# A change to a kernel

A Trainium2 kernel in Tile. Each change is traced through the code before it is run; then its result is given, and at the end why.

## The inputs

From the reference program:

~~~python
D_MODEL = 1024
BATCH = 1
SEQ = 256
DEPTH = 1
PLE_DIM = 256
EPS = 1e-6
FOX_HEADS = 8
FOX_HEAD_DIM = 64
FOX_BLOCK = 128
FOX_WIDTH = FOX_HEADS * FOX_HEAD_DIM
GDN_HEADS = 4
GDN_HEAD_DIM = 128
GDN_CONV = 4
GDN_CHUNK = 64
GDN_WIDTH = GDN_HEADS * GDN_HEAD_DIM
N_GROUPS = 4
EXPERTS_PER_GROUP = 8
N_EXPERTS = N_GROUPS * EXPERTS_PER_GROUP
TOP_K_IN_GROUP = 2
EXPERT_FF = 256
IN_SPLITS = (FOX_WIDTH, FOX_WIDTH, FOX_WIDTH, FOX_HEADS, 3 * GDN_WIDTH, GDN_HEADS, GDN_HEADS, GDN_WIDTH, D_MODEL, D_MODEL)
IN_WIDTH = 3 * FOX_WIDTH + FOX_HEADS + 4 * GDN_WIDTH + 2 * GDN_HEADS + 2 * D_MODEL
kernel_name = 'hybrid_fox_gdn_hmoe_block'
_drawn_inputs = setup_inputs
def setup_inputs(seed: int = 0) -> dict:
    key = jax.random.key(seed)
    ks = jax.random.split(key, 24)
    f32 = jnp.float32
    L = DEPTH
    def nrm(k, shape, fan_in):
        return jax.random.normal(k, shape, f32) * fan_in ** -0.5
    def gain(k, shape):
        return 1.0 + 0.02 * jax.random.normal(k, shape, f32)
    dt = jnp.exp(jax.random.uniform(ks[7], (L, GDN_HEADS), f32, minval=math.log(1e-3), maxval=math.log(1e-1)))
    return {
        'x': jax.random.normal(ks[0], (BATCH, SEQ, D_MODEL), f32),
        'p': jax.random.normal(ks[1], (L, BATCH, SEQ, PLE_DIM), f32),
        'g_mix': gain(ks[2], (L, D_MODEL)),
        'w_in': nrm(ks[3], (L, D_MODEL, IN_WIDTH), D_MODEL),
        'b_forget': jax.random.uniform(ks[4], (L, FOX_HEADS), f32, minval=1.0, maxval=6.0),
        'conv_w': nrm(ks[5], (L, GDN_CONV, 3 * GDN_WIDTH), GDN_CONV),
        'a_log': jnp.log(jax.random.uniform(ks[6], (L, GDN_HEADS), f32, minval=1.0, maxval=16.0)),
        'dt_bias': dt + jnp.log(-jnp.expm1(-dt)),
        'g_onorm': gain(ks[8], (L, GDN_HEAD_DIM)),
        'w_o_fox': nrm(ks[9], (L, FOX_WIDTH, D_MODEL), FOX_WIDTH),
        'w_o_delta': nrm(ks[10], (L, GDN_WIDTH, D_MODEL), GDN_WIDTH),
        'w_out': nrm(ks[11], (L, D_MODEL, D_MODEL), D_MODEL),
        'g_ffn': gain(ks[12], (L, D_MODEL)),
        'w_group': nrm(ks[13], (L, D_MODEL, N_GROUPS), D_MODEL),
        'b_group': 0.01 * jax.random.normal(ks[14], (L, N_GROUPS), f32),
        'w_router': nrm(ks[15], (L, D_MODEL, N_EXPERTS), D_MODEL),
        'b_router': 0.01 * jax.random.normal(ks[16], (L, N_EXPERTS), f32),
        'w_gate': nrm(ks[17], (L, N_EXPERTS, D_MODEL, EXPERT_FF), D_MODEL),
        'w_up': nrm(ks[18], (L, N_EXPERTS, D_MODEL, EXPERT_FF), D_MODEL),
        'w_down': nrm(ks[19], (L, N_EXPERTS, EXPERT_FF, D_MODEL), EXPERT_FF),
        'g_ple': gain(ks[20], (L, D_MODEL)),
        'w_ple_gate': nrm(ks[21], (L, D_MODEL, D_MODEL), D_MODEL),
        'w_ple_proj': nrm(ks[22], (L, PLE_DIM, D_MODEL), PLE_DIM),
        'g_final': gain(ks[23], (D_MODEL,)),
    }
def setup_inputs(seed=0):
    import zlib
    import numpy as np
    out = dict(_drawn_inputs(seed))
    spreads = {}
    factors = {'g_onorm': 4.485,
     'b_group': 15.056,
     'b_router': 3.624,
     'g_ple': 61.006,
     'g_final': 8.428,
     'g_ffn': 3.518}
    for name, (base, spread) in spreads.items():
        noise = np.random.default_rng([zlib.crc32(name.encode()), seed]).standard_normal(out[name].shape)
        drawn = base * np.exp(spread * noise) if base else spread * noise
        out[name] = __import__('jax').numpy.asarray(drawn.astype(out[name].dtype))
    for name, factor in factors.items():
        out[name] = (out[name] * factor).astype(out[name].dtype)
    return out
~~~

## The kernel

This version passes the check below. Parts that the changes do not touch are left out, as marked.

~~~python
import concourse.bass as bass
import concourse.tile as tile
from concourse import mybir
import math
from contextlib import ExitStack
F32 = mybir.dt.float32
F32R = mybir.dt.float32r
BF = mybir.dt.bfloat16
I32 = mybir.dt.int32
AF = mybir.ActivationFunctionType
OP = mybir.AluOpType
AX = mybir.AxisListType
# ... lines 13 to 16 left out
T = 256
E = 32
CAP = 64
NSTAY = 7
UNITS = [[0, 1, 2, 3], [4, 5], [6, 7]] + [list(range(e, e + 4)) for e in range(8, E, 4)]
NU = len(UNITS)
WPG = (7, "g")
UE, UL = NU - 2, NU - 1
FEW = 16
# ... lines 26 to 34 left out
def _cols(spec):
    at, n = {}, 0
    for name, w in spec:
        at[name] = (n, n + w)
# ... lines 39 to 45 left out
class Timed:
    def __init__(self, plan, key, eng):
        self.plan, self.key, self.eng = plan, key, eng
# ... lines 49 to 54 left out
    def cost(self, op, a):
# ... lines 56 to 66 left out
        fixed, each = {"S": (0.08, 0.00083), "V": (0.13, 0.00104), "G": (0.15, 0.0025)}[self.key]
# ... lines 68 to 74 left out
        self.at = self.end = 0.0
        self.told, self.runs = {}, []
        self.scale, self.bias = {}, 0.0
        self.P, self.S, self.V, self.G = (Timed(self, k, e) for k, e in zip("PSVG", (nc.tensor, nc.scalar, nc.vector,
                                                                                      nc.gpsimd)))
# ... lines 80 to 85 left out
    def tell(self, name, at=None):
        self.told.setdefault(name, []).append(self.end if at is None else at)
    def after(self, name, n=1):
        return lambda: 0.0 if n <= 0 else self.told[name][n - 1] if len(self.told.get(name, ())) >= n else None
    def add(self, gen, dense=False):
        r = [self.end, None, gen, dense]
        if dense:
            self.runs.append(r)
        else:
            self.runs.insert(sum(not q[3] for q in self.runs), r)
# ... lines 96 to 114 left out
class Ring:
    def __init__(self, nc, plan, queue):
        self.nc, self.plan, self.queue, self.free, self.here, self.cap = nc, plan, list(queue), [], {}, 0
        self.index, self.pieces, self.more = None, None, {}
    def add(self, pool, tag, first, last, kept=0):
        self.free += [(pool, f"{tag}{i}", self.plan.end) for i in range(first, last)]
        self.cap += last - first - kept
        self.pump()
    def take(self, dtype):
        pool, tag, at = self.free.pop(0)
# ... lines 125 to 128 left out
    def pump(self):
        while self.queue:
# ... lines 131 to 136 left out
            else:
                t, slot, at = self.take(F32)
            i = E + k
            if j is not None:
                a, b = (c * D // 2 for c in j)
                self.rows(t[:, a:b], src, self.pieces[j][:, i - FIRST:i - FIRST + 1])
                at = self.more[name, j] = self.plan.load(at, (b - a) * 512)
                if j[0]:
                    continue
            else:
# ... lines 147 to 154 left out
                at = self.plan.load(at, 1 << 20)
# ... lines 156 to 169 left out
        self.plan, self.ring, self.cap, self.ready, self.held = plan, ring, cap, {}, 0
# ... lines 171 to 214 left out
    def there(self, name, j, part=1):
# ... lines 216 to 221 left out
def hybrid_block(tc, x, p_t, w_in, w_o_fox, w_o_delta, w_out, w_gate, w_up, w_down, w_ple_gate,
                 w_ple_proj, g_final, keep_in, mix_in, out, dbg=None):
    nc = tc.nc
    plan = Plan(nc)
    V, S, P, G = plan.V, plan.S, plan.P, plan.G
    tell, after = plan.tell, plan.after
# ... lines 228 to 233 left out
    keep = outer.enter_context(tc.tile_pool(name="keep", bufs=1))
    ring_a = outer.enter_context(tc.tile_pool(name="ring_a", bufs=1))
    NA, NQ, NB, NS = 8, 4, 5, 3
# ... lines 237 to 287 left out
    ma = mixa.enter_context(tc.tile_pool(name="ma", bufs=1, side="right"))
# ... lines 289 to 296 left out
    def K(name):
        a, b = KEEP[name]
        return kp[:, a:b]
    ident = K("ident")
# ... lines 301 to 403 left out
        G.tensor_tensor(lo, w, hi.bitcast(F32), op=OP.subtract)
# ... lines 405 to 423 left out
    slots = [ring_a.tile([128, 2048], F32, name=f"rq{i}") for i in range(NQ)]
# ... lines 425 to 454 left out
        V.tensor_tensor(e12, e12, a12, op=OP.min)
# ... lines 456 to 460 left out
        V.tensor_scalar(u12, e12, 1.0, None, op0=OP.add)
        V.tensor_scalar(beta, beta, 1.0, None, op0=OP.add)
        V.reciprocal(beta, beta)
        V.tensor_scalar(bh, beta, 0.5, None, op0=OP.mult)
# ... lines 465 to 468 left out
        V.tensor_tensor(v12, v12, u12, op=OP.mult)
        yield
        V.tensor_tensor(l12, l12, v12, op=OP.subtract)
        V.scalar_tensor_tensor(l12, a12, 0.0, l12, op0=OP.max, op1=OP.add)
# ... lines 473 to 496 left out
        V.tensor_scalar(causal, K("before"), -BIG, None, op0=OP.mult)
        yield
        tell("qk", plan.end + 2.0)
        V.tensor_tensor(bw, bw, beta, op=OP.mult)
# ... lines 501 to 504 left out
        P.matmul(ps, hi, aH, start=first, stop=False)
        P.matmul(ps, hi, aL, start=False, stop=False)
        P.matmul(ps, lo, aH, start=False, stop=last)
# ... lines 508 to 529 left out
    def conv_evac(dst, base):
        def f(c, ps):
# ... lines 532 to 540 left out
            th = ma.tile([128, T], F32, name="cvt", bufs=2)
# ... lines 542 to 568 left out
        pt = ps_t("nv")
# ... lines 570 to 581 left out
    def dz_evac(c, ps):
        th = ma.tile([128, T], F32, name="cvt", bufs=2)
        S.activation(th, ps, AF.Tanh, scale=0.5)
# ... lines 585 to 590 left out
    def gdn(c):
# ... lines 592 to 632 left out
        S.activation(dt_, dt_, AF.Exp, scale=-1.0)
        yield from until("conv4", 4)
        pt = transposes(kT[:, :, cs])
# ... lines 636 to 645 left out
        pt = transposes(ym)
# ... lines 647 to 649 left out
        pg = gp()
# ... lines 651 to 671 left out
        V.tensor_tensor(x32, ident32.to_broadcast([128, 4, 32]), b32, op=OP.subtract)
# ... lines 673 to 719 left out
        pc = gp()
# ... lines 721 to 725 left out
        if c == 1:
# ... lines 727 to 730 left out
            wt = dm
# ... lines 732 to 734 left out
        pt = transposes(vT[:, :, cs])
# ... lines 736 to 767 left out
        pt = transposes(qT[:, :, cs])
# ... lines 769 to 780 left out
        V.tensor_tensor(dt_, pi, dt_, op=OP.mult)
# ... lines 782 to 797 left out
        pt = transposes(ot)
# ... lines 799 to 807 left out
    def fox(h2):
# ... lines 809 to 819 left out
        def top(ps):
            m = ma.tile([128, 6], F32, name="fmx", bufs=2)
            V.tensor_reduce(m[:, 0:1], ps[:, 0:128], axis=AX.X, op=OP.max, negate=True)
            V.tensor_reduce(m[:, 1:2], ps[:, 128:384], axis=AX.X, op=OP.max, negate=True)
            return m
        def expo(ps, m):
            p = ma.tile([128, 384], F32, name="fpr", bufs=2)
# ... lines 827 to 833 left out
        def turn(p):
            ps = ps_t("fx")
            for i in range(3):
                P.transpose(ps[:, i * 128:(i + 1) * 128], p[:, i * 128:(i + 1) * 128], ident)
            return ps
        def back(ps):
            t = ma.tile([128, 384], F32, name="fpt", bufs=2)
# ... lines 841 to 853 left out
        a = turn(pa)
# ... lines 855 to 857 left out
        b = turn(pb)
# ... lines 859 to 861 left out
        py = ps_t("fx")
        for j in range(2):
            for o in range(2):
                h = 2 * h2 + o
                v = fv[:, j, h * 64:(h + 1) * 64]
                ro = slice(o * 64, (o + 1) * 64)
                p = (ta, tb)[o]
                if j == 0:
                    P.matmul(py[ro, 0:256], v, p[:, 0:256], start=True, stop=False, skip_group_check=True)
                else:
                    P.matmul(py[ro, 128:256], v, p[:, 256:384], start=False, stop=True, skip_group_check=True)
# ... lines 873 to 878 left out
    def more():
# ... lines 880 to 882 left out
        yield after("slots", 2)
# ... lines 884 to 888 left out
    def o_proj(name, aH, aL, evac):
        for i in range(2):
            for j in range(2):
                for c in range(2):
# ... lines 893 to 895 left out
                    cc = slice(c * 128, (c + 1) * 128)
# ... lines 897 to 920 left out
    plan.HOP = 0.6
# ... lines 922 to 929 left out
    mr = outer.enter_context(tc.tile_pool(name="mr", bufs=1, side="right"))
# ... lines 931 to 935 left out
    psp = pps.enter_context(tc.tile_pool(name="psp2", bufs=1, space=PSUM))
    acc = [[ps_t(f"sum{t}{n}") for n in range(2)] for t in range(2)]
    BUFS.update(mm=2)
    count.update(mm=0, pm=0)
    plan.told.pop("mm")
    def fuse_delta(c, ps):
# ... lines 942 to 947 left out
        S.activation(mH, m, AF.Copy, scale=0.5)
        yield
        V.scalar_tensor_tensor(mL, m, 0.5, mH.bitcast(F32), op0=OP.mult, op1=OP.subtract)
        merged.append((mH, mL))
# ... lines 952 to 956 left out
    wrt = K("w_rt").rearrange("p (k c) -> p k c", k=8)
    h2T = tf.rearrange("p h t -> p (h t)").rearrange("p (t k q) -> p t k q", t=2, k=8)
    def out_proj():
        for k, ts in [(k, (0, 1)) for k in range(5)] + [(k, (t,)) for t in range(2) for k in range(5, 8)]:
# ... lines 961 to 964 left out
            for t in ts:
                tt = slice(t * 128, (t + 1) * 128)
# ... lines 967 to 984 left out
    def residual(t):
        for n in range(2):
            yield after(f"acc{t}", n + 1)
            s = slice(n * 512, (n + 1) * 512)
# ... lines 989 to 992 left out
        if t == 0:
            G.tensor_copy(xH[:, 0], parted(0))
# ... lines 995 to 1001 left out
    def lows(t, h):
        k = slice(4 * h, 4 * h + 4)
        V.tensor_tensor(xL[:, t, k], parted(t)[:, k], xH[:, t, k].bitcast(F32), op=OP.subtract)
    def squares(t, n):
        S.activation(dzs[:, 2 * n:2 * n + 2, :].rearrange("p k q -> p (k q)"), xt[:, t, n * 512:(n + 1) * 512],
                     AF.Square, scale=1.0 / 32, accum_out=st2[:, t, n:n + 1])
# ... lines 1008 to 1013 left out
    gr = keep.tile([128, 2, E, 2], F32, name="gr")
    before, first = K("before"), K("first")
# ... lines 1016 to 1026 left out
    def turned(t, n):
        pt = ps_t("mm")
        for kk in range(4):
            P.transpose(pt[:, kk * 128:(kk + 1) * 128], xt[:, t, (4 * n + kk) * 128:(4 * n + kk + 1) * 128], ident)
# ... lines 1031 to 1035 left out
    def last_tile():
# ... lines 1037 to 1050 left out
        for i in range(2):
            m = 128 // len(UNITS[i])
            for o, e in enumerate(UNITS[i]):
                S.activation(d[:, 128 * i + o * m:128 * i + (o + 1) * m], K("slots")[:, 0:m], AF.Square, scale=-1.0,
                             bias=rk[:, 0, e:e + 1])
        S.activation(g0[:, 0].rearrange("p a s -> p (a s)"), d, AF.Relu, scale=-1.0, bias=ones[:, 0:1])
# ... lines 1057 to 1061 left out
            gather(0, k)
        yield from route(1)
        rank(1)
        lows(1, 0)
        for k in range(4, 8):
            gather(0, k)
        places(1)
        yield
# ... lines 1070 to 1076 stand in the diff
    def gather(t, k):
        if t == 0 and k % 2 == 0:
            xb.append(ps_t(f"sum{k // 4}{k // 2 % 2}"))
        for part in (xH, xL):
            P.matmul(xb[k // 2][:, k % 2 * 256:k % 2 * 256 + 256], part[:, t, k, :], g0[:, t].rearrange("p a s -> p (a s)"),
                     start=t == 0 and k % 2 == 0 and part is xH,
                     stop=t == 1 and part is xL, skip_group_check=True)
    def route(t):
        yield after(f"rstd{t}")
        V.scalar_tensor_tensor(lg[:, t, :], pl[t][:, 0:36], st2[:, t, 3:4], K("b_rt"), op0=OP.mult, op1=OP.add)
        g, m, e = g4[:, t], sc[:, t], el[:, t]
        V.tensor_reduce(m[:, 0:1], lg[:, t, 0:4], axis=AX.X, op=OP.max)
        yield
        V.scalar_tensor_tensor(g, lg[:, t, 0:4], m[:, 0:1], K("lead"), op0=OP.is_ge, op1=OP.mult)
        V.tensor_reduce(m[:, 1:2], g, axis=AX.X, op=OP.max)
# ... lines 1092 to 1114 left out
    plan.add(out_proj(), dense=True)
    for t in range(2):
        plan.add(residual(t))
    plan.add(ffn_norm(0))
    plan.add(last_tile())
    G.tensor_tensor(wrt, wrt, K("g_rt")[:, :, None].to_broadcast([128, 8, 36]), op=OP.mult)
    plan.HOP = 0.15
    plan.run()
    dump("x2", xt.rearrange("p t d -> p (t d)"))
    dump("lg", lg.rearrange("p t c -> p (t c)"))
    mixb.close()
# ... lines 1126 to 1132 stand in the diff
    def turn():
        count["ga"] += 1
        return after("ga", count["ga"] - 1)
    total = [[None, None], [None, None]]
    def add_x2():
# ... lines 1138 to 1143 stand in the diff
                            xL[:, t].bitcast(F32).rearrange("p k q -> p q k"), op=OP.add)
            yield
        tell("x2in")
    def weights():
        yield after("X0", 8)
        V.tensor_scalar(sc[:, :, 0:1], m8[:, :, 0:1], -1.0, None, op0=OP.mult)
        V.tensor_reduce(sc[:, :, 1:2], lg[:, :, 0:4], axis=AX.X, op=OP.max, negate=True)
        yield
# ... lines 1152 to 1155 left out
        V.tensor_tensor(tmp, tmp, sel, op=OP.mult)
        V.tensor_reduce(sc[:, :, 3:4], tmp, axis=AX.X, op=OP.add)
# ... lines 1158 to 1162 left out
        V.tensor_tensor(gr[:, :, :, 1], tmp, sc[:, :, 4:5].to_broadcast([128, 2, E]), op=OP.mult)
        V.tensor_scalar(gr[:, :, :, 0], r.to_broadcast([128, 2, E]), 0.5, None, op0=OP.mult)
        tell("weights")
        yield
    so = mo.tile([32, 36], F32, name="so")
    perm = mo.tile([32, E], F32, name="perm")
    rkp = K("before")[:, 0:2 * E].rearrange("p (t e) -> p t e", t=2)
    grp = mo.tile([128, 2, E, 2], F32, name="grp")
# ... lines 1171 to 1173 left out
    idx = mo.tile([128, E], I32, name="idx")
    late = E - FIRST
    late_slots = K("before")[:, 2 * E:2 * E + 32]
    idp = {j: mo.tile([128, late], I32, name=f"idp{j[0]}{j[1]}") for j in dict.fromkeys(PIECES + HALVES)}
    rowf = mo.tile([128, late], F32, name="rowf")
    def order_experts():
        yield after("sel", 2)
        pt = ps_t("dn")
# ... lines 1182 to 1186 left out
        keys, key, at = so[:, 0:32], so[:, 32:33], so[:, 33:34]
        V.scalar_tensor_tensor(key, pt[0:32, 32:33], 64.0, K("base")[0:32, 32:33], op0=OP.mult, op1=OP.add)
        V.scalar_tensor_tensor(keys, pt[0:32, 0:32], 64.0, K("base")[0:32, 0:32], op0=OP.mult, op1=OP.add)
        V.tensor_scalar(keys, keys, key, None, op0=OP.is_gt)
        V.tensor_reduce(at, keys, axis=AX.X, op=OP.add)
        V.tensor_scalar(perm, K("places")[0:32, 0:32], at, None, op0=OP.is_equal)
        yield
        pt = ps_t("dn")
        P.matmul(pt[:, 0:32], K("places")[0:32, 32:33].to_broadcast([32, 128]), perm, start=True, stop=True)
        yield
        V.tensor_scalar(idx, pt[:, 0:32], K("places")[:, 33:34], None, op0=OP.add)
        tell("idx")
        V.tensor_scalar(rowf, pt[:, E - late:E], K("places")[:, 33:34], None, op0=OP.add)
# ... lines 1200 to 1203 left out
        yield from permute(rk, rkp, K("w_rt")[0:32, 0:256])
        tell("rkp")
# ... lines 1206 to 1208 left out
        r = mo.tile([128, 2, 128], F32, name="hidT").rearrange("p k s -> p (k s)")[0:32]
        yield from permute(gr[:, :, :, 1], grp[:, :, :, 1], r)
        V.tensor_copy(grp[:, :, :, 0], gr[:, :, :, 0])
        tell("grp")
        x = so[:, 0:1]
        V.tensor_scalar(x, at, -5.5, None, op0=OP.add)
        V.tensor_tensor(x, x, x, op=OP.mult)
        V.tensor_scalar(so[:, 34:35], x, 4.0, 32.0, op0=OP.is_lt, op1=OP.mult)
        V.tensor_scalar(so[:, 35:36], at, UNITS[UE][0] - 0.5, float(FEW - 32), op0=OP.is_gt, op1=OP.mult)
        V.tensor_tensor(so[:, 34:35], so[:, 34:35], so[:, 35:36], op=OP.add)
        yield
        pt = ps_t("sum00")
        P.matmul(pt[:, 0:32], so[:, 34:35].to_broadcast([32, 128]), ident[0:32, 0:32], start=True, stop=True)
# ... lines 1222 to 1224 left out
        V.tensor_reduce(big[:, 0:1], rko.rearrange("p t e -> p (t e)"), axis=AX.X, op=OP.max)
        yield
        pt = ps_t("sum00")
        P.transpose(pt[0:1, 0:128], big[:, 0:1], ident)
        yield
        V.tensor_reduce(big[0:1, 1:2], pt[0:1, 0:128], axis=AX.X, op=OP.max)
# ... lines 1231 to 1233 left out
    def permute(src, dst, r):
        pt = ps_t("sum01")
        for t in range(2):
            P.transpose(pt[0:32, t * 128:(t + 1) * 128], src[:, t], ident)
        yield
        S.copy(r, pt[0:32, 0:256])
        yield
        for t in range(2):
            P.matmul(pt[:, 256 + t * 32:288 + t * 32], r[:, t * 128:(t + 1) * 128], perm, start=True, stop=True)
        yield
        V.tensor_copy(dst, pt[:, 256:320].rearrange("p (t e) -> p t e", t=2))
# ... lines 1245 to 1265 stand in the diff
            elif i:
                one_hot(g[:, t], ranks[:, t], UNITS[2 * i] + UNITS[2 * i + 1])
            else:
                for u in us:
                    one_hot(g[:, t, u:u + 1], ranks[:, t], UNITS[u])
        if i == 0:
            lows(1, 1)
# ... lines 1273 to 1279 stand in the diff
                    yield turn()
                    pt = ps_t("ga")
# ... lines 1282 to 1293 stand in the diff
                    plan.add(features_of(i, (k - 1, k), X, xb[k // 2]))
                if k < 7:
                    continue
            yield
# ... lines 1298 to 1312 stand in the diff
        yield
    def features_of(i, ks, X, pt):
        pt = pt.rearrange("p (k a s) -> p k a s", k=len(ks), s=128)
        for kk, k in enumerate(ks):
            S.activation(X[:, :, k], pt[:, kk], AF.Copy, scale=K("g_ffn")[:, k:k + 1])
            tell(f"X{i}")
        if i:
            tell("ga")
        yield
# ... lines 1322 to 1328 stand in the diff
                names = [f"{nm}{e}" for e in u]
                yield ring.there(*names)
                yield after("hd", i * j)
                yield after("zl", 2 * (i - 1 - UE))
                w = [ring.get(n).rearrange("p (k f) -> p k f", k=8) for n in names]
# ... lines 1334 to 1342 stand in the diff
                if j == 0:
                    tell("gate")
                    plan.add(silu(i, pg[0]))
            tell("gu")
# ... lines 1347 to 1372 stand in the diff
        tell("ga")
        PR[i] = c
        tell("rows")
        yield
# ... lines 1377 to 1383 stand in the diff
        g = K("w_rt")[:, 0:256].rearrange("p (t c) -> p t c", t=2)
        for t in range(2):
            V.tensor_tensor(g[:, t].rearrange("p (a o s) -> p a o s", a=2, o=4),
                            K("slots")[:, None, None, 0:FEW].to_broadcast([128, 2, 4, FEW]),
                            rkp[:, t, None, UNITS[i][0]:UNITS[i][-1] + 1, None].to_broadcast([128, 2, 4, FEW]), op=OP.is_equal)
        yield
        yield turn()
        pc = ps_t("ga")[:, 0:256]
        for t in range(2):
# ... lines 1393 to 1399 stand in the diff
        yield
    using = []
    def hidden(i, pg):
        u = UNITS[i]
        m = 128 // len(u)
        yield after("rows", i + 1)
        yield after("th", i + 1)
        yield after("hT", i)
        yield after("rkp")
# ... lines 1409 to 1415 stand in the diff
        pt = ps_t("ga")[:, 0:256]
        for k in range(2):
            P.transpose(pt[:, k * 128:(k + 1) * 128], hd.rearrange("p (q k) -> p k q", k=2)[:, k], ident)
        using.pop()
        yield
        yield after("grp")
        hT = mo.tile([128, 2, 128], F32, name="hidT")
        S.copy(hT.rearrange("p k s -> p (k s)"), pt)
# ... lines 1424 to 1433 left out
        for n in range(2):
            if u[0] >= FIRST:
                yield ring.arrived(HALVES[n], *names)
            if i < UE:
                yield after("y", 2 * i + n)
                py = ps_t("dn")
            else:
                yield after("zl", 2 * (i - UE))
                yield (turn() if n else after("y", 2 * i))
                py = ps_t(("dn", "ga")[n])
            for k in range(2):
                for o in range(len(u)):
                    P.matmul(py[o * m:(o + 1) * m, :].rearrange("p (q d) -> p q d", q=2), hT[:, k, o * m:(o + 1) * m],
                             w[o][:, 2 * n:2 * n + 2, k, :], start=k == 0, stop=k == 1, skip_group_check=True)
            plan.add((parts if i < UE else late_parts)(i, n, py))
# ... lines 1449 to 1451 left out
    def parts(i, n, py):
        yield after("cb", 2 * (2 * i + n))
        if i == 0:
            yield after("flag")
            for t in range(2):
                total[t][n] = ps_t(f"sum{t}{n}")
        yH, yL = (mo.tile([128, 512], F32R, name=a) for a in ("yH", "yL"))
        S.copy(yH, py)
        yield
        V.tensor_tensor(yL, py, yH.bitcast(F32), op=OP.subtract)
        tell("y")
        yield
        for t in range(2):
            for y in (yH, yL):
                P.matmul(total[t][n], PR[i][:, t * 128:(t + 1) * 128], y, start=i == 0 and y is yH, stop=i == UE - 1 and y is yL)
            tell("cb")
            if i == UE - 1:
                tell(f"done{t}")
        yield
    def overflow():
        (flat, s1, _), (parts_, s2, _) = ring.take(F32), ring.take(F32R)
        def part(a, n):
            return flat[:, a:a + n]
        X = part(0, 512).rearrange("p (k s) -> p k s", k=8)
        w, tt_, rg, hT = part(512, 512), part(1024, 512), part(1536, 6).rearrange("p (t c) -> p t c", t=2), part(1664, 128)
        wt, oh, prod = part(1792, 2), part(1800, 64).rearrange("p (t e) -> p t e", t=2), part(1864, 64).rearrange("p (t e) -> p t e", t=2)
        g, c, yH, yL = parts_[:, 0:128], parts_[:, 256:512], parts_[:, 512:768], parts_[:, 768:1024]
        n = nc.values_load(flag[0:1, 0:1], min_val=0, max_val=1)
        with tc.If(n > 0):
            V.memset(big[:, 0:1], 1.0)
            V.tensor_copy(rg[:, :, 1:2], gr[:, :, 0, 0:1])
            with tc.For_i(0, E) as e:
# ... lines 1484 to 1486 left out
                for i, src in ((0, rko), (2, gr[:, :, :, 1])):
                    V.tensor_tensor(prod, src, oh, op=OP.mult)
                    V.tensor_reduce(rg[:, :, i:i + 1], prod, axis=AX.X, op=OP.add)
                with tc.For_i(0, T // 64):
                    for t in range(2):
                        V.tensor_scalar(g[:, t * 64:(t + 1) * 64], K("slots"), rg[:, t, 0:1], None, op0=OP.is_equal)
                    V.tensor_scalar(rg[:, :, 0:1], rg[:, :, 0:1], -64.0, None, op0=OP.add)
                    for k in range(8):
# ... lines 1495 to 1500 left out
                        S.activation(X[:, k, :], pt[:, 0:64], AF.Copy, scale=K("g_ffn")[:, k:k + 1])
                    pc = ps_t("ga")
                    for t in range(2):
                        P.transpose(pc[0:64, t * 128:(t + 1) * 128], g[:, t * 64:(t + 1) * 64].bitcast(F32), ident)
                    S.copy(c[0:64], pc[0:64, 0:T])
# ... lines 1506 to 1508 left out
                    V.tensor_copy(wt[0:64], pt[0:64, 0:2])
                    pt = ps_t("ga")
                    pg = [pt[:, 0:256], pt[:, 256:512]]
                    for j, ww in enumerate((w_gate, w_up)):
                        for kc in range(4):
# ... lines 1514 to 1516 left out
                            for k in range(2):
                                P.matmul(pg[j][0:64], X[:, 2 * kc + k, :], wv[:, k, :], start=kc == 0 and k == 0,
                                         stop=kc == 3 and k == 1)
                    th, hd = tt_[0:64, 0:256], tt_[0:64, 256:512]
                    S.activation(th, pg[0][0:64], AF.Tanh, scale=wt[0:64, 0:1])
                    V.scalar_tensor_tensor(th, th, 1.0, pg[0][0:64], op0=OP.add, op1=OP.mult)
                    V.scalar_tensor_tensor(hd, th, wt[0:64, 1:2], pg[1][0:64], op0=OP.mult, op1=OP.mult)
                    pt = ps_t("ga")
                    for k in range(2):
                        P.transpose(pt[:, k * 64:(k + 1) * 64], hd.rearrange("p (q k) -> p k q", k=2)[:, k], ident[0:64, 0:64])
                    S.copy(hT, pt[:, 0:128])
                    for n_ in range(4):
# ... lines 1529 to 1536 left out
                        for t in range(2):
                            for y in (yH, yL):
                                P.matmul(total[t][n_ // 2][:, (n_ % 2) * 256:(n_ % 2 + 1) * 256],
                                         c[0:64, t * 128:(t + 1) * 128], y[0:64], start=False, stop=False, skip_group_check=True)
        return s1, s2
    def crowded():
# ... lines 1543 to 1546 left out
        yield turn()
        ring.cap += 2
        was = dict(plan.free)
        slots = overflow()
        plan.free.update({key: max(was[k] for k in "PSVG") + 4.0 for key in "PSVG"})
        plan.free["D"], plan.end = was["D"], plan.free["P"]
        for slot in slots:
# ... lines 1554 to 1557 left out
    st = mo.tile([128, 2, 12], F32, name="stp")
    ple = []
    def ple_rows():
        yield after("gu", 4)
        ring.cap -= 3
        for _ in range(3):
            yield lambda: ring.free[0][2] if ring.free else None
            ple.append(ring.take(F32)[0])
        pT = ple[1][:, 0:512].rearrange("p (k t) -> p k t", k=2)
        nc.sync.dma_start(pT, p_t.rearrange("(k p) t -> p k t", p=128))
        at = plan.load(plan.end, 1 << 18)
        yield after("group", 3)
        yield ring.there("wpp0")
        yield lambda: at
        wp = ring.get("wpp0").rearrange("p (k c) -> p k c", k=2)
        for t in range(2):
            for n in range(2):
                yield turn()
# ... lines 1576 to 1579 left out
                S.activation(ple[0][:, t * D + n * 512:t * D + (n + 1) * 512], ps, AF.Copy, scale=0.5)
# ... lines 1581 to 1584 left out
    def scaled():
        for k in range(4):
            yield ring.there(f"wpg{k}")
            w = ring.get(f"wpg{k}")
            for j in range(2):
                s, g = slice(j * 1024, (j + 1) * 1024), K("g_ple")[:, 2 * k + j:2 * k + j + 1]
                if j:
                    V.tensor_scalar(w[:, s], w[:, s], g, None, op0=OP.mult)
                else:
                    S.activation(w[:, s], w[:, s], AF.Copy, scale=g)
                tell("wg")
                yield
    def wg(k, n):
        return ring.get(f"wpg{k // 2}")[:, k % 2 * 1024 + n * 512:k % 2 * 1024 + (n + 1) * 512]
# ... lines 1599 to 1605 stand in the diff
    features = []
    def feat(t):
        return features[0][:, t % 2]
    def few(a, k0, k1):
        return a[:, k0:k1, 0:4 * FEW].rearrange("p k (o s) -> p k o s", s=FEW)
    def some(a):
        return a.rearrange("p (k o s) -> p k o s", o=4, s=32)[:, :, :, 0:FEW]
    def x3(t):
        return ple[2][:, t * D:(t + 1) * D]
    def early_features(t):
        yield lambda: 0.0 if len(ple) > 2 and features else None
        for n in range(2):
# ... lines 1618 to 1621 left out
            yield turn()
            pt = ps_t("ga")
            for kk in range(4):
                P.transpose(pt[:, kk * 128:(kk + 1) * 128], x[:, kk * 128:(kk + 1) * 128], ident)
# ... lines 1626 to 1630 left out
    def z_early():
        yield after("gate", UE + 1)
        for t, n, h in ((0, 0, 0), (1, 0, 0), (0, 0, 1), (0, 1, 0), (0, 1, 1), (1, 0, 1), (1, 1, 0), (1, 1, 1)):
            yield after(f"a{t}", max(n, h) + 1)
            if h == 0:
                PR["z", t, n] = ps_t(f"sum{t}{n}")
            for k in range(4 * h, 4 * h + 4):
                yield after("wg", k + 1)
                P.matmul(PR["z", t, n], feat(t)[:, k, :], wg(k, n), start=k == 0, stop=False)
# ... lines 1640 to 1642 left out
    def product(z, a, k, n):
        for j in range(2):
            P.matmul(z[64 * j:64 * j + 64], a[:, k + j, 0:64], wg(k + j, n), start=k == 0, stop=k == 6, skip_group_check=True)
    def late_parts(i, n, py):
        yield after("yT", 2 * (i - UE))
        yield after("lp", 4 * (i - UE))
# ... lines 1649 to 1655 left out
        yield after("zearly", min(i - UE + 1, 2))
        yield after("zl", 2 * (i - UE - 1))
        yield turn()
        pt = ps_t("ga")
        for kk in range(4):
            P.transpose(pt[:, kk * 128:(kk + 1) * 128], y[:, kk * 128:(kk + 1) * 128], ident)
        yield
        S.copy(few(feat(i - UE), 4 * n, 4 * n + 4), some(pt))
# ... lines 1664 to 1666 left out
    def spread(i, j, src):
        yield after("cb", 4 * UE)
        yield after("lp", 4 * (i - UE) + j)
        yH, yL = (mo.tile([128, 512], F32R, name=a) for a in ("yH", "yL"))
        PR["late"] = yH, yL
        S.copy(yH, src)
        yield
        V.tensor_tensor(yL, src, yH.bitcast(F32), op=OP.subtract)
    def late_spread(i, n, y):
        yield from spread(i, n, y)
        yH, yL = PR["late"]
        yield
        for t in range(2):
            yield turn()
            ps = ps_t("ga")
            for part in (yH, yL):
                P.matmul(ps, PR[i][:, t * 128:(t + 1) * 128], part, start=part is yH, stop=part is yL)
# ... lines 1684 to 1688 left out
        V.tensor_tensor(x, x, ps, op=OP.add)
# ... lines 1690 to 1692 left out
    def z_late(i):
        for n in range(2):
            yield after("yT", 2 * (i - UE) + 1)
            yield after("th" if n else "y", i + 2 if n else 2 * i + 1)
            z = ps_t(("dn", "gate")[n])
            for k in range(0, 8, 2):
                yield after("yT", 2 * (i - UE) + k // 4 + 1)
                product(z, feat(i - UE), k, n)
            plan.add(z_spread(i, n, z))
    def z_spread(i, n, z):
        yield from spread(i, 2 + n, z)
        zH, zL = PR["late"]
        tell("zl")
        yield after("C2", i - UE + 1)
        yield after("hT", NU if i == UL - 1 and n else 0)
        for t in range(2):
            for part in (zH, zL):
                P.matmul(PR["z", t, n], PR["C2", i][:, t * 128:(t + 1) * 128], part, start=False, stop=False)
        tell("lp")
        yield
    def last_down(hT, names, w):
        m = 128 // len(names)
        yield lambda: ring.free[0][2] if len(ring.free) > 1 and not ring.queue else None
        PR["ly"], PR["lz"] = ring.take(F32R)[0], ring.take(F32R)[0]
        for j, (a, b) in enumerate(PIECES):
            yield ring.arrived((a, b), *names)
            yield after("zl", 2 * (UL - UE))
            yield after("ldn", j)
            py = ps_t("dn")[:, 0:256 * (b - a)]
            for k in range(2):
                for o in range(len(names)):
                    P.matmul(py[o * m:(o + 1) * m, :].rearrange("p (q d) -> p q d", q=b - a), hT[:, k, o * m:(o + 1) * m],
                             w[o][:, a:b, k, :], start=k == 0, stop=k == 1, skip_group_check=True)
            plan.add(last_y(j, py))
            yield
    def last_y(j, py):
        a, b = PIECES[j]
        n = 256 * (b - a)
        yH, yL = (PR["ly"][:, i * 1024 + 256 * a:i * 1024 + 256 * b] for i in range(2))
        S.copy(yH, py)
        yield
        V.tensor_tensor(yL, py, yH.bitcast(F32), op=OP.subtract)
# ... lines 1735 to 1738 left out
    def last_turned(j, yH, yL):
        a, b = PIECES[j]
        yield turn()
        ps = ps_t("ga")[:, 0:128 * (b - a)]
        for k in range(2 * (b - a)):
            for y in (yH, yL):
                P.matmul(ps[:, k * 64:(k + 1) * 64], y[:, k * 128:(k + 1) * 128], some(identr)[:, 0], start=y is yH, stop=y is yL,
                         skip_group_check=True)
        yield
        S.copy(feat(UL - UE)[:, 2 * a:2 * b, 0:64], ps.rearrange("p (k s) -> p k s", s=64))
# ... lines 1749 to 1751 left out
    def last_x3(j, yH, yL):
# ... lines 1753 to 1755 left out
        for t in range(2):
            if n == 512:
                yield turn()
                ps = ps_t("ga")
            elif t == 0:
# ... lines 1761 to 1763 left out
            for part in (yH, yL):
                P.matmul(pt, PR[UL][:, t * 128:(t + 1) * 128], part, start=part is yH, stop=part is yL, skip_group_check=True)
# ... lines 1766 to 1771 left out
    def last_add(j, x, ps, t):
        V.tensor_tensor(x, x, ps, op=OP.add)
# ... lines 1774 to 1776 left out
        for i in range(2) if t is None else (t,):
            S.activation(ple[1][:, 0:256 * (b - a)], x3(i)[:, 256 * a:256 * b], AF.Square, scale=1.0 / 32,
# ... lines 1779 to 1781 left out
    def norms():
# ... lines 1783 to 1789 left out
        rsqrts([(st[:, t, 4:5], st[:, t, 3:4], f"p{t}") for t in range(2)], mo, 0.5)
# ... lines 1791 to 1793 left out
    def z_last():
        zs = [ps_t(tag) for tag in ("gate", "up")]
        for j, (a, b) in enumerate(PIECES):
            for n in range(2):
                yield after("hd", NU)
                yield after(f"ly{j}")
                for k in range(2 * a, 2 * b, 2):
                    product(zs[n], feat(UL - UE), k, n)
                if b == 4:
                    plan.add(last_z(n, zs[n]))
    def last_z(n, z):
        zH, zL = (PR["lz"][:, i * 1024 + n * 512:i * 1024 + (n + 1) * 512] for i in range(2))
        S.copy(zH, z)
        yield
        V.tensor_tensor(zL, z, zH.bitcast(F32), op=OP.subtract)
        yield
        yield after("C2", NU - UE)
        for t in range(2):
            for part in (zH, zL):
                P.matmul(PR["z", t, n], PR["C2", UL][:, t * 128:(t + 1) * 128], part, start=False, stop=part is zL)
            plan.add(finish(t, n, PR["z", t, n]))
            yield
    ths = XT.rearrange("p a k s -> p (a k s)")
    def finish(t, n, z):
        s = slice(n * 512, (n + 1) * 512)
        th = ths[:, (2 * t + n) * 512:(2 * t + n + 1) * 512]
        x = x3(t)[:, s]
        yield after("norms")
        S.activation(th, z, AF.Tanh, scale=st[:, t, 4:5])
        yield
        V.scalar_tensor_tensor(th, th, 1.0, ple[0][:, t * D + n * 512:t * D + (n + 1) * 512], op0=OP.add, op1=OP.mult)
        yield
        if n:
            V.tensor_tensor(x, x, th, op=OP.add)
        else:
            x = ps_t(("dn", "ga")[t])
            P.matmul(x, ident, x3(t)[:, s], start=True, stop=False)
            P.matmul(x, ident, th, start=False, stop=True)
        yield
        S.activation(ple[1][:, 0:512], x, AF.Square, scale=1.0 / 32, accum_out=st[:, t, 5 + n:6 + n])
        tell(f"last{t}")
        if n == 0:
            V.tensor_tensor(th, x, ple[1][:, 1024:1536], op=OP.mult)
        yield
    def finals(t):
        yield after(f"last{t}", 2)
        V.scalar_tensor_tensor(st[:, t, 7:8], st[:, t, 5:6], EPS, st[:, t, 6:7], op0=OP.add, op1=OP.add)
        yield from rsqrt_steps([(st[:, t, 8:9], st[:, t, 7:8], f"f{t}")], mo)
        yield
        th, x, r = ths[:, 2 * t * 512:(2 * t + 1) * 512], x3(t)[:, 512:1024], st[:, t, 8:9]
        V.scalar_tensor_tensor(x, x, r, ple[1][:, 1536:2048], op0=OP.mult, op1=OP.mult)
        nc.sync.dma_start(out[t * 128:(t + 1) * 128, 512:1024], x)
        yield
# ... lines 1847 to 1853 stand in the diff
    plan.add(weights())
    for i in range(NU):
        plan.add(rows(i))
    for i in range(UE, NU):
        plan.add(rows2(i))
    plan.add(crowded())
    plan.add(room())
    plan.add(scaled())
# ... lines 1862 to 1864 left out
    plan.add(gate_up(), dense=True)
# ... lines 1866 to 1868 left out
    plan.add(chain(z_early(), *[z_late(i) for i in range(UE, UL)], z_last()), dense=True)
    plan.HOP = 0.15
# ... lines 1871 to 1873 left out
def pack(inputs):
# ... lines 1875 to 1887 left out
    w_rt = np.concatenate([a["w_group"][0], a["w_router"][0]], axis=1)
    keep = {
        "ident": (i == j).astype(f), "g_mix": kmajor(a["g_mix"][0]), "before": (j > i).astype(f),
        "g_ffn": a["g_ffn"][0].reshape(128, 8), "g_rt": kmajor(a["g_ffn"][0]), "g_ple": kmajor(a["g_ple"][0]),
        "b_rt": rep(np.concatenate([a["b_group"][0], a["b_router"][0]])),
        "w_rt": w_rt.reshape(8, 128, 36).transpose(1, 0, 2).reshape(128, 288), "slots": rep(np.arange(1, CAP + 1, dtype=f)),
# ... lines 1894 to 1922 left out
def kernel(**inputs):
# ... lines 1924 to 1927 left out
    for name, a in arrays_of(inputs).items():
        arrays[f"in_{name}"] = a
        args.append(nc.dram_tensor(f"in_{name}", a.shape, mybir.dt.from_np(a.dtype), kind="ExternalInput").ap())
# ... lines 1931 to 1935 left out
~~~

## The check

Each version is built for the chip and then run in the instruction-level simulator with its race detector on. The run must end, and the outputs must be finite and agree with the reference within bounds. A version can fail by a data race, a semaphore race, a deadlock, NaN or inf, wrong values, a read of memory that it has not written, or a refusal by the build. The simulator fills memory that was never written with NaN and refuses most reads of bytes that still belong to an earlier tile. Tile gives a tile its slot at its first write; tiles of one tag take their slots in the order in which the code first writes them, while other ready work may be reordered; a deadlock over slots is found when the kernel is built. The race detector takes semaphore waits and drains, with what follows from them, as order. Queue order serves between TensorE's matmuls and transposes, except in the row-tile case below; on another engine it does not order a compute instruction's write after an earlier compute instruction's read, whatever the distance. It also counts as data races, when nothing orders them, two engines on one PSUM bank and 32-partition quadrant, reads included; two matmuls from different row tiles of one tiling mode into one bank and quadrant; and two Pool instructions in which different Q7 cores both read or both write the same 16 partitions, the cores being counted from each operand's start partition. A wait on an engine's compute instruction covers its earlier compute instructions. Most reads of SBUF or PSUM bytes last written under another tensor's name are refused, padding included.

## Change 1, to the kernel above

~~~diff
--- before.py
+++ after.py
@@ -1070,7 +1070,7 @@
     xb = []
     def one_hot(g, ranks, us):
         m = g.shape[1] * 128 // len(us)
-        places_ = late_slots if us[0] >= UNITS[UE][0] else K("slots")
+        places_ = late_slots if us[0] >= UNITS[UE][0] and m > FEW else K("slots")
         V.tensor_tensor(g.rearrange("p a (e s) -> p (a e) s", s=m),
                           places_[:, None, 0:m].to_broadcast([128, len(us), m]),
                           ranks[:, us[0]:us[-1] + 1, None].to_broadcast([128, len(us), m]), op=OP.is_equal)
@@ -1126,7 +1126,12 @@
     mo = outer.enter_context(tc.tile_pool(name="mo", bufs=1))
     XT = mo.tile([128, 3, 8, 128], F32, name="XT")
     def half(i):
-        return (i % 2) ^ (i // 2 % 3 == 1)
+        return 1 if i >= UE else (i % 2) ^ (i // 2 % 3 == 1)
+    LG = UE // 2
+    def group_of(i):
+        return min(i // 2, LG)
+    def scales(i):
+        return QD[group_of(i)][1][:, i - UE + 1 if i >= UE else half(i)]
     ring.add(mo, "rc", 0, 0, -NS)
     count.update(ga=0)
     identr = mo.tile([128, 128], F32R, name="identr")
@@ -1138,6 +1143,7 @@
         S.copy(identr, ident)
         G.memset(late_slots, -1.0)
         G.tensor_copy(late_slots[:, 0:FEW], K("slots")[:, 0:FEW])
+        tell("add_x2")
         yield lambda: 0.0 if len(ple) > 2 else None
         for t in range(2):
             V.tensor_tensor(x3(t).rearrange("p (q k) -> p q k", k=8), xH[:, t].bitcast(F32).rearrange("p k q -> p q k"),
@@ -1245,21 +1251,23 @@
         yield
     QD, PR = {}, {}
     def group(i):
-        us = range(2 * i, min(2 * i + 2, NU))
-        hs = slice(half(2 * i), half(2 * i) + 1) if len(us) == 1 else slice(0, 2)
+        us = range(2 * i, 2 * i + 2)
         yield after("rows", 2 * i - 2)
         yield after("group", i - 1)
         yield after("G", i)
         g = mo.tile([128, 2, 2, 128], F32R, name="G") if i % 2 else g0
         X = XT[:, (slice(0, 2), slice(0, 3, 2), slice(1, 3))[i % 3]]
-        wt = mo.tile([128, 2, 2], F32, name="wt", bufs=2)
+        wt = mo.tile([128, 3, 2], F32, name="wt", bufs=2)
         QD[i] = (g, wt)
         if i:
             yield after("rkp")
         for t in range(2) if i else (1,):
             yield after("rk", t + 1)
             ranks = rkp if i else rk
-            if i in (1, 3) or half(2 * i) or len(us) == 1:
+            if i == LG:
+                one_hot(g[:, t, 0:1], ranks[:, t], UNITS[2 * i])
+                one_hot(g[:, t, 1:2], ranks[:, t], sum(UNITS[UE:], []))
+            elif i == 1 or half(2 * i):
                 for u in us:
                     h = half(u)
                     one_hot(g[:, t, h:h + 1], ranks[:, t], UNITS[u])
@@ -1273,7 +1281,7 @@
         tell("G")
         yield after("group", i)
         yield after("gu", max(0, 2 * i - 1))
-        m, some_k = 128 * len(us), 4 // len(us)
+        m, some_k = 256, 2
         for k in range(8):
             if i:
                 if k % some_k == 0:
@@ -1282,12 +1290,12 @@
                 a, n = k % some_k * m, 0
                 for t in range(2):
                     for part in (xH, xL):
-                        P.matmul(pt[:, a:a + m], part[:, t, k, :], g[:, t, hs].rearrange("p a s -> p (a s)"),
+                        P.matmul(pt[:, a:a + m], part[:, t, k, :], g[:, t].rearrange("p a s -> p (a s)"),
                                  start=n == 0, stop=n == 3)
                         n += 1
                 if k % some_k < some_k - 1:
                     continue
-                plan.add(features_of(i, range(k + 1 - some_k, k + 1), X[:, hs], pt))
+                plan.add(features_of(i, range(k + 1 - some_k, k + 1), X, pt))
             else:
                 gather(1, k)
                 if k % 2:
@@ -1298,15 +1306,23 @@
         yield after("grp" if i else "weights")
         yield turn()
         pt = ps_t("ga")
-        for a in range(2)[hs]:
-            u = UNITS[2 * i + (half(2 * i + a) if len(us) > 1 else 0)]
+        if i == LG:
+            G.memset(wt[:, 1:3], 0.0)
+        for a in range(3 if i == LG else 2):
+            u = UNITS[2 * i + (half(2 * i + a) if i < LG else a)]
             m = 128 // len(u)
+            n, b = (FEW, (a - 1) * 4 * FEW) if i == LG and a else (m, 0)
             for t in range(2):
                 for o, e in enumerate(u):
-                    P.matmul(pt[o * m:(o + 1) * m, 2 * a:2 * a + 2], g[:, t, a, o * m:(o + 1) * m].bitcast(F32), (grp if i else gr)[:, t, e, :],
-                             start=t == 0, stop=t == 1, skip_group_check=True)
-        yield
-        V.tensor_copy(wt[:, hs].rearrange("p a b -> p (a b)"), pt[:, 2 * hs.start:2 * hs.stop])
+                    P.matmul(pt[o * m:o * m + n, 2 * a:2 * a + 2], g[:, t, min(a, 1), b + o * n:b + (o + 1) * n].bitcast(F32),
+                             (grp if i else gr)[:, t, e, :], start=t == 0, stop=t == 1, skip_group_check=True)
+        yield
+        if i == LG:
+            V.tensor_copy(wt[:, 0], pt[:, 0:2])
+            for o in range(4):
+                V.tensor_copy(wt[32 * o:32 * o + FEW, 1:3].rearrange("p a b -> p (a b)"), pt[32 * o:32 * o + FEW, 2:6])
+        else:
+            V.tensor_copy(wt[:, 0:2].rearrange("p a b -> p (a b)"), pt[:, 0:4])
         tell("wt")
         tell("ga")
         tell("group")
@@ -1322,7 +1338,8 @@
     def gate_up():
         for i, u in enumerate(UNITS):
             m = 128 // len(u)
-            X = XT[:, i % 3]
+            X = XT.rearrange("p a k s -> p (a k s)")
+            each, at = (FEW, UE % 3 * 1024 + (i - UE) * 4 * FEW) if i >= UE else (m, i % 3 * 1024)
             yield after("th", i)
             pg = [None, None]
             for j, nm in enumerate("gu"):
@@ -1334,9 +1351,9 @@
                 pg[j] = ps_t(("gate", "up")[j])[:, 0:256]
                 for k in range(8):
                     if k % 4 == 0:
-                        yield after(f"X{i // 2}", k + 4)
+                        yield after(f"X{group_of(i)}", k + 4)
                     for o in range(len(u)):
-                        P.matmul(pg[j][o * m:(o + 1) * m], X[:, k, o * m:(o + 1) * m], w[o][:, k, :],
+                        P.matmul(pg[j][o * m:(o + 1) * m], X[:, at + k * 128 + o * each:at + k * 128 + o * each + m], w[o][:, k, :],
                                  start=k == 0, stop=k == 7, skip_group_check=True)
                 for n in names:
                     ring.done(n)
@@ -1347,26 +1364,39 @@
             plan.add(hidden(i, pg[1]))
             yield
     def silu(i, pg):
-        yield after("wt", i // 2 + 1)
-        wt = QD[i // 2][1]
+        yield after("wt", group_of(i) + 1)
         th = mo.tile([128, 256], F32, name="th")
-        S.activation(th, pg, AF.Tanh, scale=wt[:, half(i), 0:1])
+        S.activation(th, pg, AF.Tanh, scale=scales(i)[:, 0:1])
         yield
         V.scalar_tensor_tensor(th, th, 1.0, pg, op0=OP.add, op1=OP.mult)
         PR[i, "th"] = th
         tell("th")
         yield
     def rows(i):
-        yield after("G", i // 2 + 1)
+        yield after("G", group_of(i) + 1)
         yield after("rows", i)
         yield after("cb", 4 * min(i - 1, UE))
         yield after("lp", 4 * (i - 1 - UE))
         yield after("gate", 1)
-        g = QD[i // 2][0].bitcast(F32)
-        yield turn()
+        if i >= UE:
+            yield after("add_x2")
+            yield lambda: None if using else 0.0
+            using.append(i)
+            g = K("w_rt")[:, 0:256].rearrange("p (t a s) -> p t a s", t=2, a=1)
+            for t in range(2):
+                one_hot(g[:, t], rkp[:, t], UNITS[i])
+            yield
+            yield turn()
+            g = [g[:, t, 0] for t in range(2)]
+        else:
+            g = QD[i // 2][0].bitcast(F32)
+            yield turn()
+            g = [g[:, t, half(i)] for t in range(2)]
         pc = ps_t("ga")[:, 0:256]
         for t in range(2):
-            P.transpose(pc[:, t * 128:(t + 1) * 128], g[:, t, half(i)], ident)
+            P.transpose(pc[:, t * 128:(t + 1) * 128], g[t], ident)
+        if i >= UE:
+            using.pop()
         yield
         c = mo.tile([128, T], F32R, name="C", bufs=2)
         S.copy(c, pc)
@@ -1377,7 +1407,7 @@
     def rows2(i):
         yield after("crowd")
         yield after("rows", i + 1)
-        yield after("wt", UE // 2 + 1)
+        yield after("wt", LG + 1)
         yield after("lp", 4 * max(0, i - UE - 1))
         yield lambda: None if using else 0.0
         using.append(i)
@@ -1393,7 +1423,7 @@
             P.transpose(pc[:, t * 128:(t + 1) * 128], g[:, t], ident)
         using.pop()
         yield
-        PR["C2", i] = QD[UE // 2][0].rearrange("p t a s -> p (t a s)")[:, i % 2 * 256:i % 2 * 256 + 256]
+        PR["C2", i] = QD[LG][0].rearrange("p t a s -> p (t a s)")[:, i % 2 * 256:i % 2 * 256 + 256]
         S.copy(PR["C2", i], pc)
         tell("ga")
         tell("C2")
@@ -1409,7 +1439,7 @@
         yield lambda: None if using else 0.0
         using.append(i)
         hd = K("w_rt")[:, 0:256]
-        V.scalar_tensor_tensor(hd, PR.pop((i, "th")), QD[i // 2][1][:, half(i), 1:2], pg, op0=OP.mult, op1=OP.mult)
+        V.scalar_tensor_tensor(hd, PR.pop((i, "th")), scales(i)[:, 1:2], pg, op0=OP.mult, op1=OP.mult)
         tell("hd")
         yield
         yield turn()
@@ -1599,7 +1629,7 @@
     def room():
         yield after("crowd")
         yield after("x2in")
-        yield after("group", (NU + 1) // 2)
+        yield after("group", LG + 1)
         features.append(mr.tile([128, 2, 8, 128], F32, name="xx0"))
         ring.add(mr, "xx", 1, 2)
         yield
@@ -1847,7 +1877,7 @@
         S.activation(th, th, AF.Copy, scale=r)
         nc.sync.dma_start(out[t * 128:(t + 1) * 128, 0:512], th)
         yield
-    for i in range((NU + 1) // 2):
+    for i in range(LG + 1):
         plan.add(group(i))
     plan.add(add_x2())
     plan.add(order_experts())
~~~

### Trace

1. The hunks, in order.
- `one_hot`: `late_slots` is chosen only when also `m > FEW`.
- `half`, `LG`, `group_of`, `scales`: new index maps into `QD` and `wt`.
- `add_x2`: new `tell("add_x2")`.
- `group`: always two halves; `wt` grows to [128, 3, 2]; group LG packs both late units into `g[:, t, 1:2]`; gathers are always 256 wide; new `G.memset`, 16-partition matmuls into "ga", four small copies.
- `gate_up`: `X` becomes the flat `XT` view with offsets `at`, `each`.
- `silu`, `hidden`: read `scales(i)`.
- `rows`: late units build their one-hot in `K("w_rt")[:, 0:256]` under the `using` lock.
- `rows2`, `room`, the final loop: `LG` replaces `UE // 2` and `(NU + 1) // 2`.

2. Constants. `UNITS` has 3 + 6 = 9 entries, so NU = 9, UE = 7, UL = 8, LG = 3. Groups run 0..3; the old group 4 is gone. `room` waits for "group" 4, and four groups tell it. Unit 7 holds experts 24..27 and unit 8 holds 28..31. `half(6)` = 0 ^ (3 % 3 == 1) = 0; `half(7)` = `half(8)` = 1. `group_of(8)` = 3. `scales` reads `wt[:, 0]`, `wt[:, 1]`, `wt[:, 2]` for units 6, 7, 8.

3. One-hot of group 3. `one_hot(g[:, t, 1:2], ..., sum(UNITS[UE:], []))` has 8 experts, so m = 128 // 8 = 16. `m > FEW` is false and `K("slots")[0:16]` is used. Expert 24 + j takes columns 16j..16j+15. `late_slots` holds slots 1..16 and then -1, so the same 16 ranks per expert are selected as before. Unit 6 uses m = 32 and `K("slots")`. Other groups: `half(2)` = 1 and `half(4)` = 0, so i = 1 takes the per-unit branch and i = 2 the `elif i` branch, unchanged.

4. XT slots. Group 3 has `i % 3` = 0, slots 0 and 1. Half 1 lands in slot 1, flat offset 1024, and `UE % 3 * 1024` = 1024 agrees. Unit 6 reads `6 % 3 * 1024` = 0. Unit 7 reads 1024 + 128k + 16o for 32 columns; unit 8 adds 64. Last trip, i = 8, k = 7, o = 3: 1088 + 896 + 48 = 2032, range 2032..2063. This crosses into slot 2 (2048 on), below the end at 3072. Was slot 2 written under the name XT? Group 1 writes `slice(0, 3, 2)` and group 2 `slice(1, 3)` through `features_of`, all eight k. Those bytes are finite features.

5. The extra rows. Each expert's matmul fills 32 PSUM rows; rows 0..15 are its own tokens and rows 16..31 belong to a neighbour. `silu` computes `th` = (tanh(scale·pg) + 1)·pg with scale 0 there, giving pg, finite. `hidden` multiplies by `scales(i)[:, 1:2]` = 0, so `hd` is zero in rows 16..31 of each quadrant. The zeros come from `G.memset(wt[:, 1:3], 0.0)`. Before the change those rows were zero through zero features, so later code sees the same rows.

6. The `wt` matmuls at i = 3. a = 0: unit 6, m = n = 32, columns 0:2, all 128 partitions. a = 1: `UNITS[7]`, n = 16, b = 0, output `pt[32o:32o+16, 2:4]`, weights `g[:, t, 1, 16o:16o+16]`. a = 2: `UNITS[8]`, b = 64, columns 4:6. Outputs start at 0/32/64/96, as the Trainium skill's page "TensorE: Matmul & The Clock Gate" demands for column tiles. Do open groups clash? Order is a, t, o. For one a, t = 0 starts a group in each of four distinct quadrants, and t = 1 adds. The next a's `start` clears bits in the quadrant only after the earlier group has closed; the page "PSUM — Partial Sum Buffer" states that this clears bits, not data. Matmuls complete in program order. All use 128 contraction rows, so no second row tile appears.

7. The copies. `wt[:, 0]` reads `pt[:, 0:2]`, fully written. The four copies read `pt[32o:32o+16, 2:6]`, exactly the written partitions; unwritten rows 16..31 are skipped. One PSUM input each, fp32, VectorE only. The memset targets SBUF, legal for GpSimd. Its Pool neighbours: the memset spans 128 partitions from 0, each core on its own 16, as do the `late_slots` writes. For i < 3 `wt[:, 2]` is unwritten and `scales` reads only index 0 or 1 there.

8. `wt` slots, bufs = 2. Group 3 reuses group 1's slot, now first written at the memset. It needs `silu` and `hidden` of units 2 and 3 finished. Group 3 passes `after("gu", 5)` first, so gate_up(4) is issued; that needed "th" 4 and "hd" 4, which covers `silu(3)` and `hidden(3)`. All readers are emitted earlier, so no slot cycle forms.

9. `rows(7)`, `rows(8)`. `one_hot(g[:, t], rkp[:, t], UNITS[i])` has m = 32 > 16 and `us[0]` ≥ 24, so it reads `late_slots`, ordered in emission by `after("add_x2")`, told after the `G.tensor_copy`. `rkp` precedes it through "G" 4. The scratch `K("w_rt")[:, 0:256]` is shared with `hidden`, `rows2` and `permute`; `permute` ends before "rkp", and `using` is held from the write to the transposes. The write is fp32 and the transpose reads fp32. Is the lock atomic? The check returns 0.0 and the append follows on resume; `Plan.run` is left out, so whether another generator can slip between cannot be read.

10. Plan-level cycle? A holder of `using` waits on `turn()`, which needs the previous turn's `tell("ga")`. `rows`, `rows2` and `hidden` all take the lock before the turn, so no turn holder waits for the lock. The `tell("ga")` of `hidden` lies in omitted lines; the printed `after("grp")` before it depends on `permute`, which takes no turn.

11. Removed waits. Group 4 vanishes with its "wt" and "X4" tells; unit 8 now waits on "wt" 4 and "X3". `rows2` overwrites `QD[3][0]` (tile "G") after "wt" 4, when gathers and `wt` matmuls are done. `rows(6)` also reads it: `rows2(7)` waits for "rows" 8, which covers it. `rows(7)` and `rows(8)` no longer read G. The write of XT slot 1 by group 3 follows "gu" 5, and unit 4 was its last reader. `finish` writes `ths` over XT after "norms", behind the last unit.

12. Weighing. No certain fault appears. The riskiest new access is the 32-column weight read at 2032..2063 that overlaps neighbours and slot 2; it is closed by earlier XT writes and by `G.memset(wt[:, 1:3], 0.0)`. Residual risk rests in the unseen scheduler around `using` and in the builder's handling of 16-column outputs. The forecast is a pass.

Verdict before the run: it passes the check (chance of passing: 77 in 100).

### Result

The version passed the check. It also gave the right result on a Trainium2 chip.

## Why change 1 passed

A near version read memory that it had not written, or went out of bounds:

~~~text
RuntimeError: Attempt to read data for psum tensor gate_4796 (id: 251) accessed memory that's potentially conflicting with
  - gate_4577 (line 317, 
~~~

From that version to this one:

~~~diff
--- before.py
+++ after.py
@@ -1339,5 +1339,6 @@
         for i, u in enumerate(UNITS):
             m = 128 // len(u)
-            X, few_, at = (XT[:, UE % 3], FEW, (i - UE) * 4 * FEW) if i >= UE else (XT[:, i % 3], m, 0)
+            X = XT.rearrange("p a k s -> p (a k s)")
+            each, at = (FEW, UE % 3 * 1024 + (i - UE) * 4 * FEW) if i >= UE else (m, i % 3 * 1024)
             yield after("th", i)
             pg = [None, None]
@@ -1353,5 +1354,5 @@
                         yield after(f"X{group_of(i)}", k + 4)
                     for o in range(len(u)):
-                        P.matmul(pg[j][o * m:o * m + few_], X[:, k, at + o * few_:at + (o + 1) * few_], w[o][:, k, :],
+                        P.matmul(pg[j][o * m:(o + 1) * m], X[:, at + k * 128 + o * each:at + k * 128 + o * each + m], w[o][:, k, :],
                                  start=k == 0, stop=k == 7, skip_group_check=True)
                 for n in names:
~~~

The weak place is the gate and up product of late units 7 and 8, whose experts now hold only `FEW` = 16 columns each in `XT`. `silu` reads `pg` over all 128 partitions: `S.activation(th, pg, AF.Tanh, ...)`.

The near version wrote `pg[j][o * m:o * m + few_]`, rows 32o..32o+15, so rows 16..31 of each quadrant still belonged to an earlier "gate" tile. The message names that pair, `gate_4796` against `gate_4577`. It does not print the reader, which is likely this activation. The rule comes from the check and the message: most reads of bytes still owned by an earlier tile are refused. The Trainium skill's page "PSUM — Partial Sum Buffer" is milder: bytes that a matmul skips keep old data and stay readable. Finite stale rows would likely be cancelled by the zero scale on a chip (not run).

The passing line writes `pg[j][o * m:(o + 1) * m]` from m = 32 weight columns. The flat `XT` view lets the last read, 2032..2063, run into slot 2, which groups 1 and 2 wrote. `G.memset(wt[:, 1:3], 0.0)` makes `hd` zero in the spare rows.

The `wt` matmuls of units 7 and 8 also write only 16 rows per quadrant. They are safe because their copies read only `pt[32 * o:32 * o + FEW, 2:6]`.

The trace in hindsight. Steps 4 and 5 decided it: the 32-row writes, the read at 2032..2063 into written slot 2, and the zeroed scales. Step 5 noted that each matmul "fills 32 PSUM rows", but did not say that `silu`'s read of all 128 partitions requires this; step 7 made that test for `wt` alone. Steps 9 and 10 rested on the left-out `Plan.run` and on the unseen `tell("ga")` of `hidden`; step 11's "behind the last unit" cited only "norms", whose body is left out, but the printed `yield after("hd", NU)` in `z_last`, ahead of `last_z` and `finish`, bears it out. The result settles both doubts of step 12: the `using` lock held in the built schedule, and the 16-row outputs were accepted. The chip run separately gave the right result.

To carry over. When a change packs fewer live rows into a matmul's PSUM output, compare the partitions written under the new tile with those that each later reader covers. Either every row read is written, with the spare ones cancelled, or the read is narrowed to the written rows.
